# A change to a kernel

A Trainium2 kernel in Tile. Each change is traced through the code before it is run; then its result is given, and at the end why.

## The inputs

From the reference program:

~~~python
D_MODEL = 1024
BATCH = 1
SEQ = 256
DEPTH = 2
N_MIXERS = 2
N_CONV_LAYERS = (DEPTH + 1) // 2
N_MLA_LAYERS = DEPTH // 2
N_DENSE_LAYERS = (DEPTH + 1) // 2
N_MOE_LAYERS = DEPTH // 2
CONV_WIDTH = 3
N_HEADS = 8
QK_NOPE_DIM = 128
QK_ROPE_DIM = 64
QK_HEAD_DIM = QK_NOPE_DIM + QK_ROPE_DIM
V_HEAD_DIM = 128
Q_LORA_RANK = 384
KV_LORA_RANK = 256
ROPE_THETA = 10000.0
Q_BLOCK = 128
D_FF_DENSE = 2816
N_EXPERTS = 8
TOP_K = 2
D_FF_EXPERT = 2048
EPS = 1e-6
DEPTH_2 = 1
HEAD_DIM = 64
A_Q_HEADS = 8
A_KV_HEADS = 2
A_GROUP = A_Q_HEADS // A_KV_HEADS
B_HEADS = 4
B_V_DIM = 2 * HEAD_DIM
A_Q = A_Q_HEADS * HEAD_DIM
A_KV = A_KV_HEADS * HEAD_DIM
B_QK = B_HEADS * 2 * HEAD_DIM
B_V = B_HEADS * B_V_DIM
MIX_WIDTH = A_Q + B_V
IN_WIDTH = A_Q + 2 * A_KV + 2 * B_QK + B_V
D_FF = 4 * D_MODEL
GRID_W = 64
REL_BUCKETS = 32
REL_MAX_DIST = 128
_drawn_inputs = setup_inputs
def setup_inputs(seed=0):
    out = dict(first_inputs(seed))
    for name, value in second_inputs(seed + 1).items():
        if name != "x":
            out[name + "_2"] = value
    return out
def setup_inputs(seed=0):
    import zlib
    import numpy as np
    out = dict(_drawn_inputs(seed))
    spreads = {}
    factors = {'mla_q_a_norm': 8.0,
     'mla_kv_a_norm': 5.695,
     'mla_q_norm': 8.0,
     'mla_k_norm': 7.214,
     'a_q_norm_g_2': 8.0,
     'a_k_norm_g_2': 8.0,
     'b_k_norm_g_2': 10.461,
     'lambda_q1_2': 8.717,
     'lambda_k2_2': 24.414,
     'b_q_norm_g_2': 2.696,
     'b_subln_g_2': 5.709,
     'mlp_norm_g_2': 2.717}
    for name, (base, spread) in spreads.items():
        noise = np.random.default_rng([zlib.crc32(name.encode()), seed]).standard_normal(out[name].shape)
        drawn = base * np.exp(spread * noise) if base else spread * noise
        out[name] = __import__('jax').numpy.asarray(drawn.astype(out[name].dtype))
    for name, factor in factors.items():
        out[name] = (out[name] * factor).astype(out[name].dtype)
    return out
~~~

## The kernel

This version passes the check below. Parts that the changes do not touch are left out, as marked.

~~~python
import math
from contextlib import ExitStack, contextmanager
import numpy as np
import concourse.bass as bass
import concourse.tile as tile
from concourse import mybir
from concourse._compat import with_exitstack
F32 = mybir.dt.float32
F32R = mybir.dt.float32r
BF16 = mybir.dt.bfloat16
I32 = mybir.dt.int32
AF = mybir.ActivationFunctionType
OP = mybir.AluOpType
AX = mybir.AxisListType
P = 128
T = 256
D = 1024
KD = D // P
EPS = 1e-6
NEG = float(np.finfo(np.float32).min)
H, NOPE, ROPE, QK, DV = 8, 128, 64, 192, 128
QL, KL = 384, 256
FF = 2816
E, FE = 8, 2048
FF2 = 4096
LAMBDA_INIT = 0.8 - 0.6 * math.exp(-0.3 * 0)
RAW_BUFS = 8
UNIT_BUFS = 4
AHEAD = 2
IN_ORDER = (512, 0, 768, 1280, 256, 1024, 1536, 1792, 2048)
OUT_ORDER = (0, 512, 256, 768)
@with_exitstack
def block_kernel(ctx: ExitStack, tc: tile.TileContext, i, out):
    nc = tc.nc
    const = ctx.enter_context(tc.tile_pool(name="const", bufs=1))
    small = ctx.enter_context(tc.tile_pool(name="small", bufs=2))
    raws = ctx.enter_context(tc.tile_pool(name="raws", bufs=RAW_BUFS))
    units = ctx.enter_context(tc.tile_pool(name="units", bufs=UNIT_BUFS))
    acts = ctx.enter_context(tc.tile_pool(name="acts", bufs=2))
    hts = ctx.enter_context(tc.tile_pool(name="hts", bufs=2))
    psum = ctx.enter_context(tc.tile_pool(name="psum", bufs=8, space=bass.MemoryType.PSUM))
    dram = ctx.enter_context(tc.tile_pool(name="dram", bufs=1, space=bass.MemoryType.DRAM))
    def bank(name="bank"):
        return psum.tile([P, 512], F32, tag="b", name=name)
    def mm(o, lhsT, rhs, start, stop):
        nc.tensor.matmul(o, lhsT, rhs, start=start, stop=stop)
    def blocks(n, width=P):
        return [slice(k * width, (k + 1) * width) for k in range(n)]
    x = const.tile([P, 2, D], F32, name="x")
    for t in range(2):
        nc.sync.dma_start(x[:, t], i["x"][0, t * P : (t + 1) * P, :])
    @contextmanager
    def behind(*instructions):
        with ExitStack() as stack:
            for ins in instructions:
                stack.enter_context(tc.issue_after(ins.ins))
            yield
    fence = []
    def load(src, a, b):
        t = raws.tile([P, 2048], F32, tag="raw", name="raw")
        v = t[:, : a * b].rearrange("p (a b) -> p a b", a=a)
        nc.sync.dma_start(v, src.rearrange("(a p) b -> p a b", p=P))
        return v
    def split(v):
        a, b = v.shape[1], v.shape[2]
        hi = units.tile([P, 1024], F32R, tag="hi", name="w_hi")
        lo = units.tile([P, 1024], F32R, tag="lo", name="w_lo")
        hv = hi[:, : a * b].rearrange("p (a b) -> p a b", a=a)
        lv = lo[:, : a * b].rearrange("p (a b) -> p a b", a=a)
        with behind(*fence):
            nc.scalar.copy(hv, v)
            nc.vector.tensor_tensor(lv, v, hv.bitcast(F32), op=OP.subtract)
        return hv, lv
    def rows_of(w, order=None):
        for c in order or range(0, w.shape[0], 256):
            v = load(w[c : c + 256, :], 2, D)
            for k in range(2):
                yield split(v[:, k : k + 1])
    def columns_of(w):
        for c in range(0, w.shape[1], 256):
            v = load(w[:, c : c + 256], KD, 256)
            for fs in blocks(2):
                yield split(v[:, :, fs])
    def widths(n):
        return [min(512, n - c) // P for c in range(0, n, 512)]
    def up_and_down(ups, w_down):
        upper = [columns_of(w) for w in ups]
        lower = rows_of(w_down)
        behind = 0
        for n in widths(w_down.shape[0]):
            for _ in range(0, n, 2):
                for u in upper:
                    yield next(u)
                    yield next(u)
            for _ in range(behind):
                yield next(lower)
            behind = n
        yield from lower
    def weight_parts():
        w = i["conv_w_in"][0]
        upper = [columns_of(w[:, g * D : (g + 1) * D]) for g in (1, 2, 0)]
        for _ in range(0, KD, 2):
# ... lines 103 to 121 left out
        for e in range(E):
            for cs in blocks(FE // 512, 512):
                for n in ("gate", "up"):
                    for rs in blocks(2, 512):
                        v = load(i[f"moe_w_{n}"][0][e][rs, cs], 4, 512)
                        for k in range(0, 4, 2):
                            yield split(v[:, k : k + 2])
                if lower is not None:
                    for _ in range(4):
                        yield next(lower)
# ... lines 132 to 143 left out
    def get():
        while len(ready) <= AHEAD:
            ready.append(next(stream, None))
        return ready.pop(0)
    def hilo(hi, lo, src, scale=None):
        if scale is None:
            nc.scalar.copy(hi, src)
            nc.vector.tensor_tensor(lo, src, hi.bitcast(F32), op=OP.subtract)
        else:
            nc.scalar.activation(hi, src, AF.Copy, scale=scale)
            nc.vector.scalar_tensor_tensor(lo, src, scale, hi.bitcast(F32), op0=OP.mult, op1=OP.subtract)
    def mm3(o, a_hi, a_lo, w_hi, w_lo, start, stop):
        mm(o, a_hi, w_hi, start, False)
        mm(o, a_lo, w_hi, False, False)
        mm(o, a_hi, w_lo, False, stop)
    def proj_T(h, fresh=False):
        o = bank().rearrange("p (f t) -> p f t", f=2)
        for f in range(2):
            hi, lo = get()
            late, early = ((hi, h[1]), (lo, h[0])) if fresh and f == 0 else ((lo, h[0]), (hi, h[1]))
            for k in range(KD):
                mm(o[:, f], hi[:, k], h[0][:, k], k == 0, False)
            for k in range(KD):
                mm(o[:, f], early[0][:, k], early[1][:, k], False, False)
            for k in range(KD):
                mm(o[:, f], late[0][:, k], late[1][:, k], False, k == KD - 1)
        return o
    def new_acc():
        return [[bank("acc") for _ in range(2)] for _ in range(2)]
    def down(acc, parts, first=False, last=False):
        def one(t, n, a, k, w, start, stop):
            ts, ns = slice(t * P, (t + 1) * P), slice(n * 512, (n + 1) * 512)
            mm3(acc[t][n], a[0][:, k, ts], a[1][:, k, ts], w[0][:, 0, ns], w[1][:, 0, ns], start, stop)
        plain = parts[:-2] if last else parts
        for a, k in plain:
            w = get()
            for t in range(2):
                for n in range(2):
                    one(t, n, a, k, w, first, False)
            first = False
        if last:
            ws = [get() for _ in range(2)]
            for t in range(2):
                for n in range(2):
                    for (a, k), w in zip(parts[-2:], ws):
                        one(t, n, a, k, w, False, w is ws[1])
    ident = const.tile([P, P], F32, name="ident")
    nc.gpsimd.memset(ident, 1.0)
    nc.gpsimd.affine_select(ident, ident, pattern=[[-1, P]], base=0, channel_multiplier=1,
                            compare_op=OP.is_equal, fill=0.0)
    mhalf = const.tile([P, 32], F32, name="mhalf")
    nc.vector.memset(mhalf, -0.5)
    warm = const.tile([P, 1], F32, name="warm")
    nc.scalar.activation(warm, mhalf[:, 0:1], AF.Square)
    def row_bcast(pool, src, n, name, **kw):
        t = pool.tile([P, n], F32, name=name, **kw)
        nc.scalar.dma_start(t, bass.AP(tensor=src.tensor, offset=src.offset, ap=[[0, P], [1, n]]))
        return t
    gain_rows = iter([i["norm_mix"][0], i["norm_ffn"][0], i["norm_mix"][1], i["norm_ffn"][1],
                      i["attn_norm_g_2"][0], i["mlp_norm_g_2"][0]])
    def next_gain():
        src = next(gain_rows, None)
        return None if src is None else row_bcast(acts, src, D, "gain", bufs=1)
    gain = [next_gain()]
    cols = const.tile([P, 64], F32, name="cols")
    col_of = {}
    def columns(pool):
        rows = pool.tile([P, P], F32, name="rows")
        nc.vector.memset(rows, 0.0)
        r = 0
        for name, src, n in (
            ("cw", i["conv_w"][0].rearrange("k d -> (k d)"), 24),
            ("qa", i["mla_q_a_norm"][0], 3), ("kva", i["mla_kv_a_norm"][0], 2),
            ("gq", i["mla_q_norm"][0][0:NOPE], 1), ("gk", i["mla_k_norm"][0][0:NOPE], 1),
            ("sub", i["b_subln_g_2"][0], 1), ("bq", i["b_q_norm_g_2"][0], 1), ("bk", i["b_k_norm_g_2"][0], 1),
        ):
            if name in ("bq", "bk"):
                nc.scalar.dma_start(rows[r : r + 1, :].rearrange("r (c p) -> r c p", c=2),
                                    bass.AP(tensor=src.tensor, offset=src.offset, ap=[[64, 1], [0, 2], [1, 64]]))
            else:
                nc.scalar.dma_start(rows[r : r + n, :], src.rearrange("(r p) -> r p", p=P))
            col_of[name] = (r, n)
            r += n
        b = bank()
        nc.tensor.transpose(b[:, :P], rows, ident)
        nc.vector.tensor_copy(cols, b[:, :64])
        nc.vector.tensor_tensor(col("gk"), col("gk"), col("gq"), op=OP.mult)
        nc.vector.tensor_tensor(col("bk"), col("bk"), col("bq"), op=OP.mult)
        nc.vector.tensor_scalar(col("sub"), col("sub"), 1.0 - LAMBDA_INIT, None, op0=OP.mult)
    def col(name):
        r0, n = col_of[name]
        return cols[:, r0 : r0 + n]
    def power(ms, m):
        rs = small.tile([P, 32], F32, name="rs")
        nc.gpsimd.tensor_tensor(rs[:, :m], ms, mhalf[:, :m], op=OP.pow)
        return rs[:, :m]
    def norm(acc=None):
        hi = hts.tile([P, KD, T], F32R, tag="hT_hi", name="hT_hi")
        lo = hts.tile([P, KD, T], F32R, tag="hT_lo", name="hT_lo")
        xn = acts.tile([P, 2, D], F32, tag="xn", name="xn", bufs=1)
        g = gain[0]
        rs = []
        for t in range(2):
            ss = small.tile([P, 2], F32, name="ss")
            for n, ns in enumerate(blocks(2, 512)):
                last = []
                if acc is not None:
                    last = [nc.vector.tensor_tensor(x[:, t, ns], x[:, t, ns], acc[t][n], op=OP.add)]
                nc.scalar.activation(xn[:, t, ns], x[:, t, ns], AF.Square, accum_out=ss[:, n : n + 1])
            ms = small.tile([P, 1], F32, name="ms")
            nc.vector.tensor_scalar(ms, ss[:, 0:1], ss[:, 1:2], 1.0 / D, op0=OP.add, op1=OP.mult)
            mean = nc.vector.tensor_scalar(ms, ms, EPS, None, op0=OP.add)
            rs.append(power(ms, 1))
        los = []
        for t, ts in enumerate(blocks(2)):
            for n, ns in enumerate(blocks(2, 512)):
                with behind(*last):
                    last = [nc.vector.scalar_tensor_tensor(xn[:, t, ns], x[:, t, ns], rs[t], g[:, ns],
                                                           op0=OP.mult, op1=OP.mult)]
                if t == n == 0 and acc is not None:
                    last = [mean]
                v = bank().rearrange("p (k t) -> p k t", k=4)
                for k, ks in enumerate(blocks(8)[4 * n : 4 * n + 4]):
                    nc.tensor.transpose(v[:, k], xn[:, t, ks], ident)
                hv, lv = (z[:, 4 * n : 4 * n + 4, ts] for z in (hi, lo))
                copy = nc.scalar.copy(hv, v)
                los.append((lv, v, hv))
        with behind(*last):
            for j in (0, 2, 1, 3):
                lv, v, hv = los[j]
                sub = nc.vector.tensor_tensor(lv, v, hv.bitcast(F32), op=OP.subtract)
        fence[:] = [copy, sub]
        gain[0] = next_gain()
        return (hi, lo), xn
    def transposed(src, n, g):
        hi = hts.tile([P, n, T], F32R, tag="hT_hi", name="hT_hi")
        lo = hts.tile([P, n, T], F32R, tag="hT_lo", name="hT_lo")
        for k0 in range(0, n, 2):
            v = bank().rearrange("p (k t) -> p k t", k=2)
            m = min(2, n - k0)
            for k in range(k0, k0 + m):
                for t, ts in enumerate(blocks(2)):
                    nc.tensor.transpose(v[:, k - k0, ts], src[:, t, k * P : (k + 1) * P], ident)
            for k in range(k0, k0 + m):
                hilo(hi[:, k], lo[:, k], v[:, k - k0], g[:, k : k + 1])
        return hi, lo
    mla_tab = const.tile([P, 2, 4, 64], F32, name="mla_tab")
    axial_tab = const.tile([P, 2, 4, 64], F32, name="axial_tab")
    causal = const.tile([P, 384], F32, name="causal")
    lam = const.tile([P, 2], F32, name="lam")
    nlam = const.tile([P, 1], F32, name="nlam")
    wide_d = dram.tile([P, 4, 512], F32, name="wide_d")
    def mla_tables(pool):
        invf = row_bcast(pool, i["c_invf"], 32, "invf")
        posi = pool.tile([P, 2], I32, name="posi")
        with nc.allow_non_contiguous_dma(reason="256 positions"):
            nc.scalar.dma_start(posi, i["positions"].rearrange("o (t p) -> p (o t)", p=P))
        gains = [row_bcast(pool, i[f"mla_{n}_norm"][0][NOPE:QK], ROPE, f"g_{n}") for n in ("q", "k")]
        yield
        posf = pool.tile([P, 2], F32, name="posf")
        nc.vector.tensor_copy(posf, posi)
        angles = pool.tile([P, 2, 2, 32], F32, name="angles")
# ... lines 306 to 308 left out
        turns = pool.tile([P, 2, 32], F32, name="turns")
        whole = pool.tile([P, 2, 32], I32, name="whole")
# ... lines 311 to 316 left out
        for c in (c1, c2, c3):
            nc.vector.scalar_tensor_tensor(ang, turns, -c, ang, op0=OP.mult, op1=OP.add)
        over = pool.tile([P, 2, 32], F32, name="over")
        two_pi = float(np.float32(2 * math.pi))
        pi = float(np.nextafter(np.float32(math.pi), np.float32(0)))
        nc.vector.tensor_scalar(over, ang, pi, two_pi, op0=OP.is_gt, op1=OP.mult)
        nc.vector.tensor_tensor(ang, ang, over, op=OP.subtract)
        nc.vector.tensor_scalar(over, ang, -pi, two_pi, op0=OP.is_lt, op1=OP.mult)
        nc.vector.tensor_tensor(ang, ang, over, op=OP.add)
        nc.vector.tensor_scalar(over, ang, -1.0, None, op0=OP.mult)
        nc.vector.tensor_tensor(over, ang, over, op=OP.max)
        nc.vector.tensor_scalar(angles[:, 1], over, -1.0, math.pi / 2, op0=OP.mult, op1=OP.add)
        sines = pool.tile([P, 2, 2, 32], F32, name="sines")
        nc.scalar.activation(sines, angles, AF.Sin)
        sin, cos = sines[:, 0], sines[:, 1]
        nsin = pool.tile([P, 2, 32], F32, name="nsin")
# ... lines 333 to 342 left out
    def axial_tables(pool):
        axcs = pool.tile([P, 2, 2, 64], F32, name="axcs")
# ... lines 345 to 356 left out
    def bias_rows(pool):
        rb = pool.tile([32, 4], F32, name="rb")
        nc.scalar.dma_start(rb, i["rel_bias_2"])
        onehot = pool.tile([32, 512], F32, name="onehot")
        nc.scalar.dma_start(onehot, i["c_bucket"])
        yield
        wide = pool.tile([4, 512], F32, name="wide")
        b = bank()
        mm(b[:4], rb, onehot, True, True)
        nc.vector.tensor_copy(wide, b[:4])
        nc.scalar.dma_start(wide_d.rearrange("p h c -> h p c"), wide[:, None, :].to_broadcast([4, P, 512]))
    def lambda_sums(pool):
        lams = [row_bcast(pool, i[f"lambda_{n}_2"][0], 64, f"lam_{n}") for n in ("q1", "k1", "q2", "k2")]
        yield
        lj = pool.tile([P, 64], F32, name="lj")
        for s in range(2):
            nc.vector.scalar_tensor_tensor(lj, lams[2 * s], 1.0, lams[2 * s + 1], op0=OP.mult, op1=OP.mult,
                                           accum_out=lam[:, s : s + 1])
    def negated_lambda():
        nc.scalar.activation(lam, lam, AF.Exp)
        nc.vector.tensor_tensor(nlam, lam[:, 1:2], lam[:, 0:1], op=OP.subtract)
        nc.vector.tensor_scalar(nlam, nlam, -LAMBDA_INIT, None, op0=OP.add)
    with tc.tile_pool(name="conv", bufs=2) as cp:
        h, _ = norm()
        y = [hts.tile([P, KD, T], F32R, tag=f"hT_{s}", name=f"y_{s}") for s in ("hi", "lo")]
        for f0 in range(0, KD, 2):
            pc = proj_T(h, f0 == 0)
            c_sb = cp.tile([P, 2, T], F32, name="c_sb")
            nc.scalar.copy(c_sb, pc)
            pu = proj_T(h)
            if f0 == 0:
                columns(cp)
            v = cp.tile([P, 2, T + 2], F32, name="v")
            nc.vector.memset(v[:, :, 0:2], 0.0)
            nc.vector.tensor_tensor(v[:, :, 2:], c_sb, pu, op=OP.mult)
            cv = cp.tile([P, 2, T], F32, name="cv")
            for f in range(2):
                cw = [col("cw")[:, k * KD + f0 + f : k * KD + f0 + f + 1] for k in range(3)]
                nc.vector.tensor_scalar(cv[:, f], v[:, f, 0:T], cw[0], None, op0=OP.mult)
                for k in (1, 2):
                    nc.vector.scalar_tensor_tensor(cv[:, f], v[:, f, k : k + T], cw[k], cv[:, f],
                                                   op0=OP.mult, op1=OP.add)
            pb = proj_T(h)
            yv = cp.tile([P, 2, T], F32, name="yv")
            nc.vector.tensor_tensor(yv, cv, pb, op=OP.mult)
            hilo(y[0][:, f0 : f0 + 2], y[1][:, f0 : f0 + 2], yv)
        acc = new_acc()
        down(acc, [(y, k) for k in range(KD)], True, True)
    def ffn(n_ff, make):
        acc, waiting = None, []
        sizes = widths(n_ff)
        for n, size in enumerate(sizes + [0]):
            made = [make() for _ in range(size // 2)]
            if n:
                acc = acc or new_acc()
                down(acc, waiting, n == 1, n == len(sizes))
            waiting = [(a, k) for a in made for k in range(2)]
        return acc
    def new_parts(pool, shape):
        return [pool.tile(shape, F32R, name=f"a_{s}") for s in ("hi", "lo")]
    h, _ = norm(acc)
    with tc.tile_pool(name="parts0", bufs=4) as parts, tc.tile_pool(name="tables", bufs=1) as tp:
        tables = [make(tp) for make in (mla_tables, axial_tables, bias_rows, lambda_sums)]
        made = []
        def gated():
            pg = proj_T(h, not made)
            sg = acts.tile([P, 2, T], F32, tag="sg", name="sg")
# ... lines 424 to 434 left out
        acc = ffn(FF, gated)
    h, _ = norm(acc)
    with tc.tile_pool(name="mla", bufs=1) as mp, tc.tile_pool(name="heads", bufs=2) as hp:
        acc = new_acc()
# ... lines 439 to 447 left out
        room = acts.tile([P, 2, D], F32, tag="xn", name="room", bufs=1)
        cq, ckv, junk = room[:, :, :QL], room[:, :, QL : QL + KL], room[:, :, QL + KL :]
        ss = mp.tile([P, 4], F32, name="ss4")
        ms = mp.tile([P, 4], F32, name="ms4")
        kr = mp.tile([P, 2, ROPE], F32, name="kr")
        ssr = mp.tile([P, 2], F32, name="ssr")
# ... lines 454 to 471 left out
        def rotate(dst, src, tab, n, tmp):
            a, b = (v[:, None, :].to_broadcast([P, n, 64]) for v in tab)
            nc.vector.tensor_tensor(tmp, src, a, op=OP.mult)
            nc.vector.tensor_tensor(dst[:, :, 0:32], src[:, :, 32:64], b[:, :, 0:32], op=OP.mult)
            nc.vector.tensor_tensor(dst[:, :, 32:64], src[:, :, 0:32], b[:, :, 32:64], op=OP.mult)
            nc.gpsimd.tensor_tensor(dst, dst, tmp, op=OP.add)
        kr1 = mp.tile([P, 2, 1, ROPE], F32, name="kr1")
        krt = mp.tile([P, 1, ROPE], F32, name="krt")
        for t in range(2):
            rotate(kr1[:, t], kr[:, t, None, :], (mla_tab[:, t, 2], mla_tab[:, t, 3]), 1, krt)
        oT = [hts.tile([P, H, T], F32R, tag=f"hT_{s}", name=f"o_{s}") for s in ("hi", "lo")]
        def two_heads(p):
# ... lines 484 to 493 left out
            ss = hp.tile([P, 8], F32, name="ss8")
            junk = hp.tile([P, QK], F32, name="junk")
# ... lines 496 to 505 left out
            r = hp.tile([P, 8], F32, name="r8")
            nc.gpsimd.tensor_tensor(r, ss, mhalf[:, :8], op=OP.pow)
            q_sb = hp.tile([P, 2, 384], F32, name="q_sb")
            k_sb = hp.tile([P, 2, 384], F32, name="k_sb")
            v_sb = hp.tile([P, 2, 2, DV], F32, name="v_sb")
            tmp = hp.tile([P, 2, 2, ROPE], F32, name="tmp")
# ... lines 512 to 522 left out
            qT = hp.tile([P, 3, T], F32, name="qT")
            kT = hp.tile([P, 3, T], F32, name="kT")
# ... lines 525 to 537 left out
            for hh in range(2):
# ... lines 539 to 543 left out
                s = hp.tile([P, 384], F32, name="s", bufs=4)
                mx = hp.tile([P, 2], F32, name="mx", bufs=4)
                sm = hp.tile([P, 2], F32, name="sm", bufs=4)
# ... lines 547 to 561 left out
            for s, sm in probs:
# ... lines 563 to 565 left out
                pT = hp.tile([P, 384], F32, name="pT", bufs=4)
# ... lines 567 to 574 left out
        def advance(tasks):
            for task in list(tasks):
                if next(task, tasks) is tasks:
                    tasks.remove(task)
        acc = None
# ... lines 580 to 590 left out
        down(acc, [(oT, k) for k in range(4, 8)], False, True)
    with tc.tile_pool(name="moe", bufs=1) as ep, tc.tile_pool(name="parts1", bufs=3) as parts:
        slots = ep.tile([P, T], F32, name="slots")
        nc.gpsimd.iota(slots, pattern=[[1, T]], base=-4096, channel_multiplier=0, allow_small_or_imprecise_dtypes=True)
        pos = ep.tile([P, 2, E], F32, name="pos")
        gate = ep.tile([P, 2, E], F32, name="gate")
        most_i = ep.tile([P, 1], I32, name="most_i")
        h_hi = ep.tile([P, 2, D], F32R, name="h_hi")
        h_lo = ep.tile([P, 2, D], F32R, name="h_lo")
        with tc.tile_pool(name="route", bufs=1) as rp:
            wr = rp.tile([P, KD, E], F32, name="wr")
            nc.scalar.dma_start(wr, i["moe_router"][0].rearrange("(k p) e -> p k e", p=P))
            zero = rp.tile([P, 1, 1], F32, name="zero")
            nc.gpsimd.memset(zero, 0.0)
            wr_hi = rp.tile([P, KD, P], F32R, name="wr_hi")
            wr_lo = rp.tile([P, KD, P], F32R, name="wr_lo")
# ... lines 607 to 609 left out
            ones = rp.tile([P, P], BF16, name="ones")
            nc.gpsimd.memset(ones, 1.0)
            before = rp.tile([P, P], BF16, name="before")
            nc.gpsimd.affine_select(before, ones, pattern=[[1, P]], base=0, channel_multiplier=-1,
                                    compare_op=OP.is_gt, fill=0.0)
            lower = rp.tile([P, 2, E, E], F32, name="lower")
            nc.gpsimd.memset(lower, 1.0)
            nc.gpsimd.affine_select(lower, lower, pattern=[[0, 2], [1, E], [-1, E]], base=0, channel_multiplier=0,
                                    compare_op=OP.is_gt, fill=0.0)
            h, xn = norm(acc)
            lT = bank()[:, :T]
            for k in range(KD):
                mm(lT, wr_hi[:, k], h[0][:, k], k == 0, False)
                mm(lT, wr_hi[:, k], h[1][:, k], False, False)
                mm(lT, wr_lo[:, k], h[0][:, k], False, k == KD - 1)
            lT_sb = rp.tile([E, T], F32, name="lT_sb")
            nc.vector.tensor_copy(lT_sb, lT[:E])
            pl = bank()[:, : 2 * E].rearrange("p (t e) -> p t e", t=2)
            for t, ts in enumerate(blocks(2)):
                nc.tensor.transpose(pl[:, t], lT_sb[:, ts], ident[:E, :E])
            halved = nc.scalar.copy(h_hi, xn)
            tied = rp.tile([P, 2, E, E], F32, name="tied")
            lg = rp.tile([P, 2, E], F32, name="lg")
# ... lines 633 to 635 left out
            ahead = rp.tile([P, 2, E, E], F32, name="ahead")
            nc.vector.tensor_tensor(ahead, other, me, op=OP.is_gt)
            nc.vector.tensor_tensor(tied, other, me, op=OP.is_equal)
            nc.vector.tensor_tensor(tied, tied, lower, op=OP.mult)
            nc.vector.tensor_tensor(ahead, ahead, tied, op=OP.add)
            rank = rp.tile([P, 2, E], F32, name="rank")
            nc.vector.tensor_reduce(rank, ahead, axis=AX.X, op=OP.add)
            selb = rp.tile([P, 2, E], BF16, name="selb")
            nc.vector.tensor_scalar(selb, rank, 2.0, None, op0=OP.is_lt)
            pp = bank()[:, : 3 * E].rearrange("p (t e) -> p t e", t=3)
            mm(pp[:, 0], before, selb[:, 0], True, True)
            mm(pp[:, 1], ones, selb[:, 0], True, False)
            mm(pp[:, 1], before, selb[:, 1], False, True)
            mm(pp[:, 2], ones, selb[:, 0], True, False)
            mm(pp[:, 2], ones, selb[:, 1], False, True)
            nc.vector.scalar_tensor_tensor(pos, selb, -4096.0, pp[:, 0:2], op0=OP.mult, op1=OP.add)
            most = rp.tile([P, 1], F32, name="most")
            nc.vector.tensor_reduce(most, pp[:, 2], axis=AX.X, op=OP.max)
            nc.vector.tensor_copy(most_i, most)
            def gates():
                mx = rp.tile([P, 2], F32, name="mxe")
                nc.vector.tensor_reduce(mx, lg, axis=AX.X, op=OP.max, negate=True)
                sm = rp.tile([P, 2, 2], F32, name="sme")
                for t in range(2):
# ... lines 660 to 662 left out
                for t in range(2):
                    nc.vector.scalar_tensor_tensor(gate[:, t], gate[:, t], sm[:, 0, t : t + 1], selb[:, t],
                                                   op0=OP.mult, op1=OP.mult)
                nc.vector.tensor_reduce(sm[:, 1], gate, axis=AX.X, op=OP.add)
                nc.vector.reciprocal(sm[:, 1], sm[:, 1])
                for t in range(2):
                    nc.vector.tensor_scalar(gate[:, t], gate[:, t], sm[:, 1, t : t + 1], None, op0=OP.mult)
            chosen = [None]
            def choice(e0):
                pick = ep.tile([P, 2, 2, P], F32R, name="pick", bufs=2)
                for t in range(2):
                    chosen[0] = nc.vector.tensor_tensor(pick[:, t], slots[:, None, :P].to_broadcast([P, 2, P]),
                                                        pos[:, t, e0 : e0 + 2, None].to_broadcast([P, 2, P]),
                                                        op=OP.is_equal)
                return pick
            pick = choice(0)
            fence[:] = [halved, *chosen]
            with behind(*chosen):
                nc.vector.tensor_tensor(h_lo, xn, h_hi.bitcast(F32), op=OP.subtract)
                gates()
        def gather(pick):
            hi = hts.tile([P, KD, T], F32R, tag="hT_hi", name="x_hi")
            lo = hts.tile([P, KD, T], F32R, tag="hT_lo", name="x_lo")
            for src, dst, copy in ((h_hi, hi, nc.scalar.copy), (h_lo, lo, nc.vector.tensor_copy)):
                for k0 in range(0, KD, 2):
                    v = bank().rearrange("p (k s) -> p k s", k=2)
                    for k in range(2):
                        ks = slice((k0 + k) * P, (k0 + k + 1) * P)
                        for t in range(2):
                            mm(v[:, k], src[:, t, ks], pick[:, t].rearrange("p e s -> p (e s)"), t == 0, t == 1)
                    copy(dst[:, k0 : k0 + 2], v)
            return hi, lo
        def placing(pick, e):
            put = ep.tile([P, T], F32R, name="put", bufs=2)
            gslot = ep.tile([P, 1], F32, name="gslot", bufs=2)
            b = bank()
            for t, ts in enumerate(blocks(2)):
                nc.tensor.transpose(b[:, ts], pick[:, t, e % 2].bitcast(F32), ident)
            for t in range(2):
                mm(b[:, T : T + 1], pick[:, t, e % 2].bitcast(F32), gate[:, t, e : e + 1], t == 0, t == 1)
            nc.scalar.copy(put, b[:, :T])
            nc.vector.tensor_copy(gslot, b[:, T : T + 1])
            return put, gslot
        def wide(xe):
            b = bank()
            for k0 in range(0, KD, 2):
                w = get()
                for k in range(2):
                    mm3(b, xe[0][:, k0 + k], xe[1][:, k0 + k], w[0][:, k], w[1][:, k], k0 + k == 0, k0 + k == KD - 1)
            return b
        def gated_y(place, yb):
            y = acts.tile([P, 2, D], F32R, tag="xn", name="y", bufs=1)
            for n, ns in enumerate(blocks(2, 512)):
                hilo(y[:, 0, ns], y[:, 1, ns], yb[n], place[1])
            return place[0], y
        def scatter(put, y, rows_first=False):
            places = [(t, n) for t in range(2) for n in range(2)]
            for t, n in sorted(places, key=lambda v: v if rows_first else v[::-1]):
                ts, ns = blocks(2)[t], blocks(2, 512)[n]
                b = bank()
                mm(b, put[:, ts], y[:, 0, ns], True, False)
                mm(b, put[:, ts], y[:, 1, ns], False, True)
                nc.vector.tensor_tensor(x[:, t, ns], x[:, t, ns], b, op=OP.add)
        NC = FE // 512
        def the_rest():
            wg_all, wu_all, wd_all = (i[f"moe_w_{n}"][0] for n in ("gate", "up", "down"))
            n_most = nc.values_load(most_i[0:1, 0:1], min_val=0, max_val=T)
            with tc.If(n_most > P), tc.tile_pool(name="rest", bufs=1) as rp:
                pick2 = rp.tile([P, 2, P], F32, name="pick2")
                put2 = rp.tile([P, T], F32, name="put2")
                g2 = rp.tile([P, 1], F32, name="g2")
                def streamed(src):
                    w = rp.tile([P, 512], F32, name="w", bufs=2)
                    nc.sync.dma_start(w, src)
                    return w
                for e in range(E):
                    for t in range(2):
                        nc.vector.tensor_tensor(pick2[:, t], slots[:, P:T], pos[:, t, e : e + 1].to_broadcast([P, P]),
                                                op=OP.is_equal)
                    room = hts.tile([P, 2, D], F32, tag="hT_lo", name="room")
                    x2 = room[:, 0].rearrange("p (k s) -> p k s", k=KD)
                    y2 = room[:, 1]
                    b = bank()
                    for t, ts in enumerate(blocks(2)):
                        nc.tensor.transpose(b[:, ts], pick2[:, t], ident)
                    nc.vector.tensor_copy(put2, b[:, :T])
                    b = bank()
# ... lines 750 to 752 left out
                    for k0 in range(0, KD, 4):
                        v = bank().rearrange("p (k s) -> p k s", k=4)
                        for k in range(4):
                            ks = slice((k0 + k) * P, (k0 + k + 1) * P)
                            for t in range(2):
                                mm(v[:, k], h_hi[:, t, ks].bitcast(F32), pick2[:, t], t == 0, False)
                                mm(v[:, k], h_lo[:, t, ks].bitcast(F32), pick2[:, t], False, t == 1)
                        nc.vector.tensor_copy(x2[:, k0 : k0 + 4], v)
                    yb = [bank("yb") for _ in range(2)]
                    for c, cs in enumerate(blocks(NC, 512)):
                        both = []
                        for w_all in (wg_all, wu_all):
                            b = bank()
                            for k, ks in enumerate(blocks(KD)):
                                mm(b, x2[:, k], streamed(w_all[e][ks, cs]), k == 0, k == KD - 1)
                            both.append(b)
                        sg = acts.tile([P, 512], F32, tag="sg", name="sg")
                        nc.scalar.activation(sg, both[0], AF.Silu)
                        nc.vector.tensor_tensor(sg, sg, both[1], op=OP.mult)
                        bt = bank()
                        for fs in blocks(4):
                            nc.tensor.transpose(bt[:, fs], sg[:, fs], ident)
                        a2 = rp.tile([P, 4, P], F32, name="a2")
                        nc.vector.tensor_copy(a2, bt.rearrange("p (f s) -> p f s", f=4))
                        for f in range(4):
                            for n, ns in enumerate(blocks(2, 512)):
                                mm(yb[n], a2[:, f], streamed(wd_all[e][c * 512 + f * P : c * 512 + (f + 1) * P, ns]),
                                   c + f == 0, c == NC - 1 and f == 3)
                    for n, ns in enumerate(blocks(2, 512)):
                        nc.vector.tensor_scalar(y2[:, ns], yb[n], g2, None, op0=OP.mult)
                    for t, ts in enumerate(blocks(2)):
                        for ns in blocks(2, 512):
                            b = bank()
                            mm(b, put2[:, ts], y2[:, ns], True, True)
                            nc.vector.tensor_tensor(x[:, t, ns], x[:, t, ns], b, op=OP.add)
        pair = gather(pick)
        a = yb = place = done = None
        for g in range(E * NC + 1):
            e, c = divmod(g, NC)
            if g < E * NC:
                xe = [v[:, :, blocks(2)[e % 2]] for v in pair]
                if c == 0:
                    new_place = placing(pick, e)
                bg = wide(xe)
                sg = acts.tile([P, 512], F32, tag="sg", name="sg")
                nc.scalar.activation(sg, bg, AF.Silu)
                bu = wide(xe)
                nc.vector.tensor_tensor(sg, sg, bu, op=OP.mult)
            if done is not None:
                scatter(*done)
                done = None
            if g:
                c0 = (g - 1) % NC
                if c0 == 0:
                    yb = [bank("yb") for _ in range(2)]
                for k in range(4):
                    w = get()
                    for n, ns in enumerate(blocks(2, 512)):
                        mm3(yb[n], a[0][:, k], a[1][:, k], w[0][:, 0, ns], w[1][:, 0, ns],
                            c0 + k == 0, c0 == NC - 1 and k == 3)
                if c0 == NC - 1:
                    done = gated_y(place, yb)
            if g < E * NC:
                if c == 0:
                    place = new_place
                if c == NC - 1 and e % 2 == 1 and e + 1 < E:
                    pick = choice(e + 1)
                    pair = gather(pick)
                bt = bank()
                for fs in blocks(4):
                    nc.tensor.transpose(bt[:, fs], sg[:, fs], ident)
                a = new_parts(parts, [P, 4, P])
                hilo(a[0], a[1], bt.rearrange("p (f s) -> p f s", f=4))
        the_rest()
        scatter(*done, True)
    h, _ = norm()
    with tc.tile_pool(name="two", bufs=1) as bp, tc.tile_pool(name="heads2", bufs=2) as hp:
        bias = acts.tile([P, 2, 4, T], F32, tag="xn", name="bias", bufs=1)
        for t in range(2):
            nc.scalar.dma_start(
                bias[:, t],
                bass.AP(tensor=wide_d.tensor, offset=wide_d.offset + 255 - t * P, ap=[[2047, P], [512, 4], [1, T]]))
        aqT = bp.tile([P, 4, T], F32, name="aqT")
        akT = bp.tile([P, 2, T], F32, name="akT")
        bqT = bp.tile([P, 4, T], F32, name="bqT")
        bkT = bp.tile([P, 4, T], F32, name="bkT")
        va = bp.tile([P, 2, P], F32, name="va")
        vb = bp.tile([P, 2, 512], F32, name="vb")
        raq = bp.tile([P, 2, 2, 4], F32, name="raq")
        rbq = bp.tile([P, 2, 2, 4], F32, name="rbq")
        mT = [hts.tile([P, KD, T], F32R, tag=f"hT_{s}", name=f"m_{s}") for s in ("hi", "lo")]
        def columns_in():
            o = bank().rearrange("p (t c) -> p t c", t=2)
            ws = (get(), get())
            for t, ts in enumerate(blocks(2)):
                for k in range(KD):
                    w = ws[k // 4]
                    mm3(o[:, t], h[0][:, k, ts], h[1][:, k, ts], w[0][:, k % 4], w[1][:, k % 4], k == 0, k == KD - 1)
            return o
        def square_sums(v, n):
            sq = hp.tile([P, 2, n, 64], F32, name="sq", bufs=1)
            nc.scalar.activation(sq, v, AF.Square)
            ss = hp.tile([P, 2, n], F32, name="ss64")
            nc.vector.tensor_reduce(ss, sq, axis=AX.X, op=OP.add)
            return ss
        def power_of(dst, ss, a, b):
            nc.vector.tensor_scalar(ss, ss, a, b, op0=OP.mult, op1=OP.add)
            n = ss.shape[2]
            nc.gpsimd.tensor_tensor(dst, ss, mhalf[:, : 2 * n].rearrange("p (t h) -> p t h", t=2), op=OP.pow)
        def rotate2(dst, src, tab, n):
            tmp = hp.tile([P, 2, n, 64], F32, name="tmp2", bufs=1)
            for t in range(2):
                nc.vector.tensor_tensor(tmp[:, t], src[:, t], axial_tab[:, t, tab, None, :].to_broadcast([P, n, 64]),
                                        op=OP.mult)
                sv = axial_tab[:, t, tab + 1].rearrange("p (a s d) -> p a s d", a=2, s=2)
                dv, xv = (z[:, t].rearrange("p h (a s d) -> p h a s d", a=2, s=2) for z in (dst, src))
                for s in range(2):
                    nc.vector.tensor_tensor(dv[:, :, :, s], xv[:, :, :, 1 - s],
                                            sv[:, None, :, s].to_broadcast([P, n, 2, 16]), op=OP.mult)
            nc.gpsimd.tensor_tensor(dst, dst, tmp, op=OP.add)
        def turn(dst, y, copy):
            v = bank().rearrange("p (j t) -> p j t", j=2)
            for t, ts in enumerate(blocks(2)):
                for j in range(2):
                    nc.tensor.transpose(v[:, j, ts], y[:, t, j], ident)
            copy(dst, v)
        def keys_a():
            o = columns_in()
            v = o[:, :, :P].rearrange("p t (h d) -> p t h d", h=2)
            ss = square_sums(v, 2)
            nc.scalar.copy(va, o[:, :, P:])
            yield
            rs = hp.tile([P, 2, 2], F32, name="rs2")
            power_of(rs, ss, 1.0 / 64, EPS)
            y = hp.tile([P, 2, 2, 64], F32, name="yk", bufs=1)
            rotate2(y, v, 2, 2)
            yd = hp.tile([P, 2, 2, 2, 64], F32, name="yd", bufs=1)
            for c in range(2):
                nc.vector.tensor_tensor(yd[:, :, :, c], y, rs[:, :, :, None].to_broadcast([P, 2, 2, 64]), op=OP.mult)
            yield
            turn(akT, yd.rearrange("p t j c d -> p t j (c d)"), nc.scalar.copy)
        def queries_a(u):
            o = columns_in()
            v = o.rearrange("p t (h d) -> p t h d", h=4)
            ss = square_sums(v, 4)
            yield
            power_of(raq[:, u], ss, 1.0, 64 * EPS)
            y = hp.tile([P, 2, 4, 64], F32, name="yq")
            rotate2(y, v, 0, 4)
            yield
            turn(aqT[:, 2 * u : 2 * u + 2], y.rearrange("p t (j c) d -> p t j (c d)", j=2), nc.vector.tensor_copy)
        def queries_b(u):
            o = columns_in()
            v = o.rearrange("p t (h d) -> p t h d", h=4)
            ss = square_sums(v, 4)
            y = hp.tile([P, 2, 256], F32, name="yq")
            nc.scalar.copy(y, o)
            yield
            power_of(rbq[:, u], ss, 1.0, 64 * EPS)
            yield
            turn(bqT[:, 2 * u : 2 * u + 2], y.rearrange("p t (j c) -> p t j c", j=2), nc.vector.tensor_copy)
        def keys_b(u):
            o = columns_in()
            v = o.rearrange("p t (h d) -> p t h d", h=4)
            ss = square_sums(v, 4)
            yield
            rs = hp.tile([P, 2, 4], F32, name="rs4")
            power_of(rs, ss, 1.0 / 64, EPS)
            y = hp.tile([P, 2, 4, 64], F32, name="yq")
            nc.vector.tensor_tensor(y, v, rs[:, :, :, None].to_broadcast([P, 2, 4, 64]), op=OP.mult)
            yield
            turn(bkT[:, 2 * u : 2 * u + 2], y.rearrange("p t (j c) d -> p t j (c d)", j=2),
                 lambda d, s: nc.scalar.activation(d, s, AF.Copy, scale=col("bk")))
        def values_b(u):
            o = columns_in()
            nc.scalar.copy(vb[:, :, u * 256 : (u + 1) * 256], o)
            yield
        def scores(qT, kT, j, jk):
            res = [bank().rearrange("p (t k) -> p t k", t=2) for _ in range(2)]
            for t, ts in enumerate(blocks(2)):
                for c, rows in enumerate(blocks(2, 64)):
                    mm(res[c][:, t], qT[rows, j, ts], kT[rows, jk], True, True)
            return res
        def turned(s, copy):
            v = bank().rearrange("p (k q) -> p k q", k=2)
            for t, ts in enumerate(blocks(2)):
                for k, ks in enumerate(blocks(2)):
                    nc.tensor.transpose(v[:, k, ts], s[:, t, ks], ident)
            pT = hp.tile([P, 2, T], F32, name="pT", bufs=3)
            copy(pT, v)
            return pT
        def heads_a(j):
            probs = []
            for c, b in enumerate(scores(aqT, akT, j, j // 2)):
                s = hp.tile([P, 2, T], F32, name="s", bufs=5)
                rq = raq[:, j // 2, :, 2 * (j % 2) + c]
                mx = hp.tile([P, 2], F32, name="mx", bufs=4)
                nc.vector.tensor_reduce(mx, b, axis=AX.X, op=OP.max, negate=True)
                nc.vector.tensor_tensor(mx, mx, rq, op=OP.mult)
                sm = hp.tile([P, 2], F32, name="sm", bufs=4)
# ... lines 953 to 969 left out
        def heads_b(hh):
            probs = []
            for c, b in enumerate(scores(bqT, bkT, hh, hh)):
                s = hp.tile([P, 2, T], F32, name="s", bufs=5)
                rq = rbq[:, hh // 2, :, 2 * (hh % 2) + c]
                mx = hp.tile([P, 2], F32, name="mx", bufs=4)
                sm = hp.tile([P, 2], F32, name="sm", bufs=4)
# ... lines 977 to 999 left out
            ss = hp.tile([P, 2], F32, name="ssb")
            mb = hp.tile([P, 2, P], F32, name="mb")
# ... lines 1002 to 1004 left out
            rs = hp.tile([P, 2], F32, name="rsb")
# ... lines 1006 to 1012 left out
        at = {0: [keys_a()], 1: [queries_a(0)], 2: [queries_b(0)], 3: [keys_b(0), heads_a(0)],
              4: [queries_a(1), heads_a(1)], 5: [queries_b(1), heads_b(0)], 6: [keys_b(1), heads_b(1)],
              7: [values_b(0), heads_a(2)], 8: [values_b(1), heads_a(3), heads_b(2)], 9: [heads_b(3)]}
        tasks = []
        step = 0
        acc = None
# ... lines 1019 to 1025 left out
        down(acc, [(mT, k) for k in (6, 7)], False, True)
    h, _ = norm(acc)
    with tc.tile_pool(name="parts2", bufs=4) as parts:
        def squared():
            pu = proj_T(h)
            r = acts.tile([P, 2, T], F32, tag="sg", name="sg")
            nc.scalar.activation(r, pu, AF.Relu)
            nc.vector.tensor_tensor(r, r, r, op=OP.mult)
            a = new_parts(parts, [P, 2, T])
            hilo(a[0], a[1], r)
            return a
        acc = ffn(FF2, squared)
    for t in range(2):
        for n, ns in enumerate(blocks(2, 512)):
# ... lines 1040 to 1059 left out
_INS = [
# ... lines 1061 to 1066 left out
def kernel(**inputs):
# ... lines 1068 to 1072 left out
    for name, a in given.items():
        arrays[f"in_{name}_dram"] = a
        aps[name] = nc.dram_tensor(f"in_{name}_dram", a.shape, mybir.dt.from_np(a.dtype), kind="ExternalInput").ap()
    out = nc.dram_tensor("out_0_dram", (1, T, D), F32, kind="ExternalOutput").ap()
# ... lines 1077 to 1081 left out
~~~

## The check

Each version is built for the chip and then run in the instruction-level simulator with its race detector on. The run must end, and the outputs must be finite and agree with the reference within bounds. A version can fail by a data race, a semaphore race, a deadlock, NaN or inf, wrong values, a read of memory that it has not written, or a refusal by the build. The simulator fills memory that was never written with NaN and refuses most reads of bytes that still belong to an earlier tile. Tile gives a tile its slot at its first write; tiles of one tag take their slots in the order in which the code first writes them, while other ready work may be reordered; a deadlock over slots is found when the kernel is built. The race detector takes semaphore waits and drains, with what follows from them, as order. Queue order serves between TensorE's matmuls and transposes, except in the row-tile case below; on another engine it does not order a compute instruction's write after an earlier compute instruction's read, whatever the distance. It also counts as data races, when nothing orders them, two engines on one PSUM bank and 32-partition quadrant, reads included; two matmuls from different row tiles of one tiling mode into one bank and quadrant; and two Pool instructions in which different Q7 cores both read or both write the same 16 partitions, the cores being counted from each operand's start partition. A wait on an engine's compute instruction covers its earlier compute instructions. Most reads of SBUF or PSUM bytes last written under another tensor's name are refused, padding included.

## Change 1, to the kernel above

~~~diff
--- before.py
+++ after.py
@@ -806,6 +806,8 @@
                 if c0 == 0:
                     yb = [bank("yb") for _ in range(2)]
                 for k in range(4):
+                    if g == E * NC - 1 and k == 2:
+                        the_rest()
                     w = get()
                     for n, ns in enumerate(blocks(2, 512)):
                         mm3(yb[n], a[0][:, k], a[1][:, k], w[0][:, 0, ns], w[1][:, 0, ns],
@@ -823,7 +825,6 @@
                     nc.tensor.transpose(bt[:, fs], sg[:, fs], ident)
                 a = new_parts(parts, [P, 4, P])
                 hilo(a[0], a[1], bt.rearrange("p (f s) -> p f s", f=4))
-        the_rest()
         scatter(*done, True)
     h, _ = norm()
     with tc.tile_pool(name="two", bufs=1) as bp, tc.tile_pool(name="heads2", bufs=2) as hp:
~~~

### Trace

1. Hunk 1 calls `the_rest()` inside the down-projection loop when `g == E * NC - 1 and k == 2`. It touches PSUM tag "b" (8 slots), `acts` tag "sg", `hts` tag "hT_lo", pool "rest", `x`, `h_hi`, `h_lo`, `most_i`, and places the `tc.If` block inside an open `yb` group. Hunk 2 removes the call that stood before `scatter(*done, True)`.

2. Indices. `NC = 2048 // 512 = 4`, `E * NC = 32`, so the call lands at g = 31: e = 7, c = 3, `c0 = 30 % 4 = 2`. Trips 0 to 30 and the code of trip 32 are unchanged. The block is scheduled as a discrete unit: instructions outside it cannot be interleaved with those inside it.

3. Among the tiles alive across the block, at g = 31, k = 2:
- outer `yb`, two banks, first written at g = 29 and last read by `gated_y` at g = 32;
- `a` (parts1), read at k = 2 and 3;
- outer `sg` of g = 31, written by `nc.scalar.activation(sg, bg, AF.Silu)`, read after the block by `nc.tensor.transpose(bt[:, fs], sg[:, fs], ident)`;
- `place`, and the prefetched `units` tiles.
`bg` and `bu` have had their last reads already. `done` is None here, since expert 6 was scattered at g = 29.

4. Do the PSUM slots suffice? The old position also had no outer `yb` alive, as `gated_y` had read it at g = 32; now two of eight banks are held, leaving six. Inside the block, per expert: inner `yb` (2), `both` (2), `bt` (1). `both` is freed by the Silu and the multiply before `bt` is needed, and even all together they make five. The `v` banks of the gather are each freed by `tensor_copy(x2[:, k0 : k0 + 4], v)`. The final `b` banks come while at most two inner `yb` live. Lines 750 to 752 are left out; they follow a printed `b = bank()`. Six slots cover the printed demand.

5. Does a `start=True` matmul inside the block clear the bits of the open outer group? The Trainium skill, page "PSUM — Partial Sum Buffer", says a first matmul clears the written-bits only in the bank that holds its output. Every tile of tag "b" is `[P, 512]` F32, 2 KiB per partition, a whole bank, and the outer `yb` keeps its slots while alive. The k = 2 matmuls, with `c0 + k == 0` false, therefore still add to the partial sums.

6. Tag "sg", `acts` with `bufs=2`. The outer `sg` holds one slot through the block. The block writes `sg = acts.tile([P, 512], F32, tag="sg", name="sg")` 32 times. Each is last read by its four transposes, which come before the next one's first write in code order. The first needs the slot of g = 30's `sg`, whose last read was the transposes at the end of g = 30. One slot rotates among them; slower, with no cycle.

7. Tag "hT_lo", `bufs=2`. `room` is taken once per expert. The current `pair` was gathered at g = 23 (e = 5, c = 3); at g = 31 `e + 1 < E` is false, so there is no new gather. Its last read is `bu = wide(xe)` at g = 31, written before the call. The previous pair is long dead. Both slots are available to `room`.

8. Tags "raw", "hi", "lo". The block streams through `rp.tile(... name="w", bufs=2)` and never calls `get()`, so held `units` tiles block nothing inside. With `AHEAD = 2`, each `get()` leaves two parts in `ready`; they are split before the block and read after it, within four slots, as on every other trip. The `nc.sync.dma_start` loads traced before the block wait for raw slots whose readers (`split`) are earlier in the stream: each load is at most two parts ahead, against eight slots.

9. Data. The block reads `h_hi`, `h_lo`, `pos`, `slots`, `most_i`, all written in or before the route section, and adds into `x`. Before: experts 0 to 6, rest, expert 7. After: the same order of additions, since expert 7's scatter stays last. `h_hi` does not depend on `x` any more, so the values agree whether or not the branch is taken. Tag "xn" is not used in the printed block; the outer `y` now comes after it. Pool "rest" has the same size with the same enclosing pools open, so SBUF demand is unchanged.

10. Races. Block accesses to `x` are VectorE read-modify-writes on a tracked tile; slot reuse waits on tile release. No operand or engine changes.

11. Weighing. No fault follows from the printed lines. The riskiest point is slot pressure inside the discrete block: two held banks and one held "sg" slot. It is closed by the five-of-six bank count and by `nc.tensor.transpose(bt[:, fs], sg[:, fs], ident)` inside the block freeing each inner `sg`. A build-time slot deadlock from scheduling remains the residual risk. The forecast is a pass.

Verdict before the run: it passes the check (chance of passing: 72 in 100).

### Result

The version deadlocked.

~~~text
DeadlockException: Deadlock detected!
Tile gain_12613 (needed by I-12614, InstDMACopy from kernel.py::200) is waiting for a slot of tag 'gain' (without tag= or offset=, a tile's tag is its name) of pool 'acts' (bufs=1); all of that tag's slots are held by gain_4137.
Tile bank_9274 (needed by I-9264, BassTileConditionalBlock from kernel.py::730) is waiting for a slot of tag 'b' of pool 'psum' (bufs=8); only 2 of that tag's slots are held (by yb_8934, yb_8935), but this control-flow block can't start until as many are free as its body uses.
Tile w_hi_12519 (needed by I-12521, InstTensorCopy from kernel.py::71) is waiting for a slot of tag 'hi' of pool 'units' (bufs=4); all of that tag's slots are held by w_hi_12466, w_hi_12476, w_hi_12497, w_hi_12507.
Tile raw_13329 (needed by I-13330, InstDMACopy from kernel.py::62) is waiting for a slot of tag 'raw' (without tag= or offset=, a tile's tag is its name) of pool 'raws' (bufs=8); all of that tag's slots are held by raw_12517, raw_12635, raw_12714, raw_12794, raw_12867, raw_12965, raw_13083, raw_13209.
If the tiles on a line above must be live at the same time, raise bufs= for their tag or give some of them another tag.
  line 1078, in kernel: with tile.TileContext(nc) as tc:
~~~

## Trying a fix

The second line of the message is the root: the block of `tc.If(n_most > P)` cannot start until as many slots of tag 'b' (bufs=8) are free as its body uses, and yb_8934 and yb_8935 hold 2. Those are the outer `yb`, written from g = 29 and read by `gated_y` at g = 32, so the added call at g = 31, k = 2 finds 6 free. Each `bank()` in the body makes a new tile, so the body likely spreads over all 8; step 4 counted only live values. The gain, w_hi and raw lines are work queued behind it. The repair can bound the body to at most 6 banks. Reusing named tiles does so and keeps the early call. The body's `sg` has the same slip: 32 tiles over bufs=2 beside a held outer `sg`.

~~~diff
--- before.py
+++ after.py
@@ -732,4 +732,10 @@
                 put2 = rp.tile([P, T], F32, name="put2")
                 g2 = rp.tile([P, 1], F32, name="g2")
+                sg = acts.tile([P, 512], F32, tag="sg", name="sg")
+                yb = [psum.tile([P, 512], F32, tag="b", name="rest_yb") for _ in range(2)]
+                banks = [psum.tile([P, 512], F32, tag="b", name="rest_bank") for _ in range(3)]
+                def bank():
+                    banks.append(banks.pop(0))
+                    return banks[-1]
                 def streamed(src):
                     w = rp.tile([P, 512], F32, name="w", bufs=2)
@@ -759,5 +765,4 @@
                                 mm(v[:, k], h_lo[:, t, ks].bitcast(F32), pick2[:, t], False, t == 1)
                         nc.vector.tensor_copy(x2[:, k0 : k0 + 4], v)
-                    yb = [bank("yb") for _ in range(2)]
                     for c, cs in enumerate(blocks(NC, 512)):
                         both = []
@@ -767,5 +772,4 @@
                                 mm(b, x2[:, k], streamed(w_all[e][ks, cs]), k == 0, k == KD - 1)
                             both.append(b)
-                        sg = acts.tile([P, 512], F32, tag="sg", name="sg")
                         nc.scalar.activation(sg, both[0], AF.Silu)
                         nc.vector.tensor_tensor(sg, sg, both[1], op=OP.mult)
~~~

The body now names five banks and one `sg`, against six and one free, so neither tag can block its start. Three rotating banks cover `both` and `bt`, and Tile orders each reuse after the last read. `room` finds both "hT_lo" slots free, as the last `wide(xe)` precedes the call. Risks are the left-out lines 750 to 752 and another slot count that the first one hid; both look smaller than the closed fault. Chance of passing: 82 in 100.

The patched version passed the check.

The pass confirms that a body naming five banks of tag "b" can start beside the two held by the outer `yb`; the patched version was not run on a chip. It cures the fault and keeps the early call. Inside the body each reuse of one of the three rotating banks, of the inner `yb` or of `sg` is ordered after that tile's last read. The single `sg` was not tested alone. `room` is still a new tile per expert, so an earlier call beside a live `pair` should be checked for "hT_lo".

## Why change 1 failed

The waits close a cycle, because the outer `yb` gives its slots back only after `gated_y(place, yb)`, which needs the `bt` of g = 31, a tile of tag "b" first written after the block's. Before the change, `gated_y` had read `yb` into `y` in SBUF by then, so no bank was held across the block.

On a chip. The build stops while the instructions are being ordered, so no program exists and nothing reaches a chip.

The trace in hindsight. Step 4 went wrong: "Six slots cover the printed demand." It assumed, unchecked, that a `tc.If` body takes slots from whatever is free. The printed body calls `bank()` 22 times per expert: `b`, `b`, `v`, `v`, two `yb`, 12 in the chunk loop and four final `b`. The five banks that step 4 allowed for were not what the block waited for, since six were free and it did not start. In the patched version the body names five tiles of the tag in all.

Step 6 made the same assumption: "One slot rotates among them". Whether the body's many `sg` tiles would have blocked the start too is not shown, since the message names no such wait and the patch mended both tags at once. Step 11 named slot pressure but closed it on these counts. Step 3 holds for the tag that decided: it had listed the outer `yb` as alive across the block.

To carry over. When a `tc.If` block is moved, list every tile alive across it and, for each tag that the body also allocates, check that the free slots cover what the body uses at entry, not its peak of live tiles. A held tile whose last read has to wait for the block, or for work behind it, cannot give its slot back first; a fixed set of tiles, reused inside the body, bounds what the body asks for.
